# A change to a kernel

A Trainium2 kernel in raw Bass. Each change is traced through the code before it is run; then its result is given, and at the end why.

## The inputs

From the reference program:

~~~python
D_MODEL = 1024
BATCH = 1
SEQ = 512
DEPTH = 2
HEAD_DIM = 64
N_Q_HEADS = 8
N_KV_HEADS = 2
GQA_GROUP = N_Q_HEADS // N_KV_HEADS
ATTN_WIDTH = N_Q_HEADS * HEAD_DIM
KV_WIDTH = N_KV_HEADS * HEAD_DIM
N_CONV_GROUPS = 8
CONV_WIDTH = N_CONV_GROUPS * HEAD_DIM
MIX_WIDTH = ATTN_WIDTH + CONV_WIDTH
CONV_K = 3
WINDOW = 128
BLOCK = 128
D_FF = 2816
NORM_EPS = 1e-6
Q_END = ATTN_WIDTH
K_END = Q_END + KV_WIDTH
V_END = K_END + KV_WIDTH
CB_END = V_END + CONV_WIDTH
CC_END = CB_END + CONV_WIDTH
CH_END = CC_END + CONV_WIDTH
IN_WIDTH = CH_END
DEPTH_2 = 1
CONV_CH = D_MODEL // 2
CONV_WIDTH_2 = 31
MLA_HEADS = 8
QK_NOPE = D_MODEL // 16
QK_ROPE = D_MODEL // 32
V_DIM = D_MODEL // 16
Q_LORA = 3 * D_MODEL // 8
KV_LORA = D_MODEL // 4
N_BRANCH = 2
IN_COLS = 2 * CONV_CH + Q_LORA + KV_LORA + QK_ROPE + N_BRANCH * D_MODEL
MEM_LEN = 256
X_HEADS = 4
X_HEAD_DIM = D_MODEL // 8
D_FF_2 = 4 * D_MODEL
Q_BLOCK = 128
ROPE_THETA = 10000.0
EPS = 1e-6
_drawn_inputs = setup_inputs
def setup_inputs(seed=0):
    out = dict(first_inputs(seed))
    for name, value in second_inputs(seed + 1).items():
        if name != "x":
            out[name + "_2"] = value
    return out
def setup_inputs(seed=0):
    import zlib
    import numpy as np
    out = dict(_drawn_inputs(seed))
    spreads = {}
    factors = {'attn_sink': 4.452,
     'norm_mix_g_2': 6.8,
     'conv_b_2': 4.358,
     'conv_ln_g_2': 7.323,
     'conv_ln_b_2': 8.0,
     'q_norm_g_2': 8.0,
     'kv_norm_g_2': 8.0,
     'norm_xattn_g_2': 8.0,
     'norm_mem_g_2': 8.0,
     'norm_mlp_g_2': 10.12,
     'final_norm_g_2': 8.003}
    for name, (base, spread) in spreads.items():
        noise = np.random.default_rng([zlib.crc32(name.encode()), seed]).standard_normal(out[name].shape)
        drawn = base * np.exp(spread * noise) if base else spread * noise
        out[name] = __import__('jax').numpy.asarray(drawn.astype(out[name].dtype))
    for name, factor in factors.items():
        out[name] = (out[name] * factor).astype(out[name].dtype)
    return out
~~~

## The kernel

This version passes the check below. Parts that the changes do not touch are left out, as marked.

~~~python
from collections import namedtuple
from contextlib import ExitStack
import concourse.bass as bass
from concourse import mybir
P = 128
ALU = mybir.AluOpType
ACT = mybir.ActivationFunctionType
AX = mybir.AxisListType
F32 = mybir.dt.float32
F32R = mybir.dt.float32r
ds = bass.ds
RING = 4
AHEAD = 3
UNIT = 8 * P
LANDED = 64
MASKED = 1e30
def build(nc, t, out):
    S, D = t["x"].shape[1:]
    L, _, FF = t["ffn1_wg"].shape
    KC = D // P
    TB = S // P
    FC = FF // P
    EPS = 1e-6
# ... lines 24 to 27 left out
    CC = CW // P
# ... lines 29 to 37 left out
    QC, KVC = QL // P, KVL // P
# ... lines 39 to 45 left out
    FP = FF2 // P // 2
# ... lines 47 to 54 left out
    QT = S // 2
# ... lines 56 to 63 left out
        for grp, (f0, f1) in enumerate(groups[1:]):
# ... lines 65 to 79 left out
    MGROUPS = [(0, 6), (6, 12), (12, 18), (18, 24), (24, 2 * FP)]
    MFAST = (2 * FP - MPLAIN) // 2
# ... lines 82 to 86 left out
    with ctx:
        def sem(name):
            return ctx.enter_context(nc.semaphore(name))
        LINE, ROW = 64, 512
        base = (nc.sbuf_base + LINE - 1) // LINE * LINE
        at = [base]
# ... lines 93 to 100 left out
        ones = sb("ones", P)
# ... lines 102 to 104 left out
        fin = sb("fin", 2 * TB)
        aligned(4 * S)
        x = sb("x", KC * S)
        X_AT = at[0]
# ... lines 109 to 111 left out
        whi = sb("whi", RING * UNIT, F32R)
        wlo = sb("wlo", RING * UNIT, F32R)
        P2_AT = at[0]
        inv = sb("inv", S)
        acc = sb("acc", S)
# ... lines 117 to 122 left out
        gains = sb("gains", 13 * KC)
# ... lines 124 to 143 left out
        tmp = [sb(f"tmp{i}", S) for i in range(4)]
# ... lines 145 to 167 left out
        at[0] = region
# ... lines 169 to 171 left out
        at[0] = region
# ... lines 173 to 185 left out
        assert at[0] <= top, (at[0] - top)
        at[0] = region
        gate_a = sb("gate_a", KC * S)
        latf = sb("latf", (QC + KVC) * S, off=at[0])
        a2h = sb("a2h", CC * S, F32R)
        a2l = sb("a2l", CC * S, F32R)
        sq7 = sb("sq7", KC * S, off=at[0])
# ... lines 193 to 196 left out
        gate_d = sb("gate_d", (QC + KVC) * S, off=at[0])
        lath = sb("lath", (QC + KVC) * S, F32R)
        chi = sb("chi", CC * S, F32R, off=at[0])
        latl = sb("latl", (QC + KVC) * S, F32R)
        zpad = sb("zpad", CC * ZW)
        clo = sb("clo", CC * S, F32R, off=at[0])
        zc = sb("zc", CC * S)
        lsq = sb("lsq", (QC + KVC) * S, off=at[0])
# ... lines 205 to 208 left out
        assert at[0] <= nc.sbuf_usable_end, (at[0], nc.sbuf_usable_end)
        gate = [gate_a[:, i * S:(i + 1) * S] for i in range(KC)] + [gate_b8[:, :]] \
            + [zpad[:, i * ZW + PADZ:(i + 1) * ZW] for i in (0, 2)] + [gate_d[:, i * S:(i + 1) * S] for i in range(5)]
        at[0] = x.manual_sbuf_range[0]
        v2st = sb("v2st", 2 * TB * S, F32R)
        v2_half = lambda i, e: v2st[:, 2 * i * S:2 * (i + 1) * S].rearrange("p (h n) -> p h n", n=P)[:, :, e * HD:(e + 1) * HD]
        mgh, mgl = xhi, xlo
        at[0] = X_AT
# ... lines 217 to 219 left out
        at[0] = region
        xbh = sb("xbh", KC * S, F32R)
        xbl = sb("xbl", KC * S, F32R)
        memr = sb("memr", MB * D)
        mscr = sb("mscr", MB * D, off=at[0])
# ... lines 225 to 232 left out
        assert at[0] <= nc.sbuf_usable_end, (at[0], nc.sbuf_usable_end)
        at[0] = region
        a3h = sb("a3h", H3 * S, F32R)
        a3l = sb("a3l", H3 * S, F32R)
        at[0] = region
        at[0] = top
        xg = sb("xg", KC * S, off=X_AT)
        at[0] = region + 2 * FP * S * 4
        assert at[0] + 2 * KC * S * 2 <= nc.sbuf_usable_end, at[0]
        yout = sb("yout", 2 * TB * 512, off=at[0])
        bank = [ctx.enter_context(nc.psum_tensor(f"bank{i}", [P, 512], F32)) for i in range(3)]
        psS = ctx.enter_context(nc.psum_tensor("psS", [P, 1024], F32))
        psT = ctx.enter_context(nc.psum_tensor("psT", [P, 1024], F32))
        psO = ctx.enter_context(nc.psum_tensor("psO", [P, 512], F32))
        gate_b = [bank[0], psS[:, 0:512]]
        up_b = [bank[1], bank[2]]
# ... lines 249 to 255 stand in the diff
        v3_b = [bank[0], bank[1]]
        tap_b = bank[2][:, :]
# ... lines 258 to 264 stand in the diff
        s_hi = sem("weights_hi_ready")
        s_split = sem("weights_split")
        s_used = sem("weights_used")
        s_first = sem("first_params_landed")
        s_par2 = sem("params2_landed")
        s_rows = sem("param_rows_turned")
        s_gn = sem("params_in_columns")
# ... lines 272 to 276 left out
        s_x = sem("x_ready")
# ... lines 278 to 281 left out
        s_ss = sem("sum_of_squares")
        s_var = sem("variance_ready")
        s_rt = sem("root_ready")
# ... lines 285 to 390 left out
        d_oh = sem("cross_out_hi_ready")
        d_ol = sem("cross_out_lo_ready")
        m_r = sem("mlp_relu_done")
        m_sq = sem("mlp_squared")
        m_hi = sem("mlp_hi_ready")
        m_lo = sem("mlp_lo_ready")
        s_o = sem("out_scaled")
# ... lines 398 to 403 stand in the diff
        k_xh = sem("x_quarter_sums_hi_ready")
        k_xl = sem("x_quarter_sums_lo_ready")
        k_t = sem("weight_sums_made")
        k_h = sem("corner_weights_hi_ready")
        k_lo = sem("fast_weights_lo_ready")
        k_pe = sem("fast_product_done")
        k_sn = sem("fast_partial_copied")
# ... lines 411 to 431 left out
        C_XO = C_X3 + len(ORDER3)
        C_MLP = C_XO + KC // 2
        WINDOWS_AT = MPLAIN + 1
        MLAST_AT = WINDOWS_AT + 4 * MFAST
        assert (C_MLP + WINDOWS_AT) % RING == 0
        FIRST_G, FIRST_ADD = sum(net.fast for net in NETS), 2 * L * ADDS
        FINAL1, LATQ, LATKV, FIRSTN, LNVAR, XATTN, MLPN, FINAL2 = range(3 * L, 3 * L + 8)
        SUM7, SUMQ, SUMKV, SUMLN = range(FINAL1 + 1, FINAL1 + 5)
        G67, GX, GM, G6, GF, GMEM, G7 = range(3 * L, 3 * L + 7)
# ... lines 441 to 458 left out
        early = [bank[0][:, :], bank[1][:, :], down_b[0], down_b[1], bank[2][:, :],
                 bank[0][:, :], bank[1][:, :], down_b[0], down_b[1], bank[0][:, :]]
        bank_of = dict(zip(FRONT, early))
        bank_of[("hq", 0)], bank_of[("hk", 0)] = bank[1][:, :], down_b[1]
        bank_of[("a", 2)], bank_of[("g", 2)] = bank[0][:, :], down_b[0]
# ... lines 464 to 469 left out
        def hidden(tile):
            s = tile % MHT
            if s < HT:
                return chunk(hhi, s), chunk(hlo, s)
            return ((hid12h[:, :], hid12l[:, :]), (hid13h[:, :], hid13l[:, :]))[s - HT]
        mlp_tiles = lambda grp: MGROUPS[grp][1] - MGROUPS[grp][0]
# ... lines 476 to 478 left out
        def slot(c):
            return c % RING
        def wcols(buf, c, k, n=P):
            a = slot(c) * UNIT + k * P
            return buf[:, a:a + n]
        def chunk(buf, c, lo=0, n=S):
            return buf[:, c * S + lo:c * S + lo + n]
# ... lines 486 to 492 stand in the diff
            cs = slice(i * (D // 2), (i + 1) * (D // 2))
            eng.dma_start(xin[:, :].rearrange("p (i d) -> p i d", i=TB)[:, :, cs],
                          t["x"].rearrange("o (i p) d -> p (o i) d", p=P)[:, :, cs]).then_inc(s_xin[i], 16)
        def unit_of(kind, i):
            return C_IN + ORDER.index((kind, i))
        def cross_unit(kind, i):
# ... lines 499 to 509 left out
        def _(sp):
            def slot_free(c, q):
                sp.wait_ge(s_split, q + (c + 1))
            def dst(c, k0, k1):
                a = slot(c) * UNIT
                return raw[:, a + k0 * P:a + k1 * P].rearrange("p (k n) -> p k n", n=P)
# ... lines 516 to 518 left out
            def cols(w, l, k0, k1, j0):
                v = w[ds(l, 1), k0 * P:k1 * P, ds(j0, P)]
                return v.rearrange("o (k p) n -> p (o k) n", p=P)
            def ffn(c0, q0, l, nf, wg, wu, wd):
                net = NETS[nf]
                PLAIN, FAST, GROUPS, SIDES, LAST_AT = net.plain, net.fast, net.groups, net.sides, net.last_at
                def down_rows(u, grp, m):
                    load(c0 + u, q0, cols(wd, l, GROUPS[grp][0], GROUPS[grp][1], m * P))
                def side_rows(w, i):
# ... lines 528 to 532 left out
                    for grp, m in chunks:
                        ks = [k for g_, m_, k in unit if m_ == m]
                        k0 = GROUPS[grp][0] + ks[0]
                        sp.dma_start(dst(c, at_k, at_k + len(ks)), cols(wd, l, k0, k0 + len(ks), m * P)
# ... lines 537 to 597 left out
            first = {"a": A0, "g": GT0, "q": CQ0, "kv": CKV0, "gate": GL0}
            vw = t["w_ukv_2"][0].rearrange("(k p) (h t n) -> p k h t n", p=P, t=2, n=HD)
            for j, (kind, i) in enumerate(ORDER):
                c = C_IN + j
                if kind in first:
                    load(c, 0, c2(w, 0, KC, first[kind] + i * P))
                    if (kind, i) == ("kv", 1):
                        sp.wait_ge(s_x, (FINAL1 + 1) * KC)
# ... lines 606 to 661 left out
            def mlp_side_rows(w, i):
# ... lines 663 to 666 left out
                for j, (grp, m) in enumerate(chunks):
                    ks = [k for g_, m_, k in MSIDES[w, i] if (g_, m_) == (grp, m)]
                    k0 = MGROUPS[grp][0] + ks[0]
# ... lines 670 to 684 left out
            for i in range(TB):
                for hf in range(2):
                    sp.wait_ge(s_oc[hf], i + 1)
                sp.dma_start(ov[:, i, :], yout[:, i * D:(i + 1) * D]).then_inc(s_out[i % 2], 16)
            for i in range(2):
                sp.wait_ge(s_out[i], 16 * TB // 2)
        @block.tensor
        def _(pe):
            def unit(c, q, dest, tiles, rhs_hi, rhs_lo, start=True, stop=True, ready=None):
                pe.wait_ge(s_split, q + (c + 1 + RING))
# ... lines 695 to 767 left out
            def ffn(c0, q0, N, nf, sum_at):
# ... lines 769 to 856 left out
                def last_down(m, k0, k1):
                    n, f0 = tiles_in(-1), GROUPS[-1][0]
# ... lines 859 to 879 left out
            def scores(l, s):
                blk, g = s // 2, s % 2
                n = P if blk == 0 else 2 * P
                k0 = max(blk - 1, 0) * P
# ... lines 884 to 1010 left out
            def project(h, part):
                c = unit_of("head", h)
                dest, k0, n, l0 = (bank_of[("hq", h)], 0, QC, 0) if part == "q" else (bank_of[("hk", h)], QC, KVC, QC)
# ... lines 1014 to 1218 left out
            def cross_v(j):
                c = cross_unit("v", j)
                pe.wait_ge(s_split, c + 1 + RING)
# ... lines 1222 to 1255 left out
            def cross_out(m, heads):
                c, i = C_XO + m // 2, m % 2
                pe.wait_ge(s_split, c + 1 + RING)
# ... lines 1259 to 1269 left out
            pe.wait_ge(s_sq, (FINAL1 + 2) * KC)
            pe.matmul(psO[:, :], ones[:, :], acc[:, :], start=True, stop=True).then_inc(s_ss, 1)
            cross_q(0, lambda k: pe.wait_ge(s_xl, (FINAL1 + 1) * KC + k + 1))
# ... lines 1273 to 1314 left out
            def mlp_sum():
                pe.wait_ge(s_sq, (FINAL1 + 3) * KC)
                pe.matmul(psO[:, :], ones[:, :], acc[:, :], start=True, stop=True).then_inc(s_ss, 1)
# ... lines 1318 to 1329 left out
            def mlp_side(w, i):
                for j, (grp, m, k) in enumerate(MSIDES[w, i]):
# ... lines 1332 to 1336 left out
                    if m == 0:
                        pe.wait_ge(m_lo, MGROUPS[grp][0] + k + 1)
                    a, dest = (2 * i + 1) * UNIT + j * P, side_b[r % 3]
                    hh, hl = hidden(MGROUPS[grp][0] + k)
                    pe.matmul(dest, whi[:, a:a + P], hh, start=k == 0, stop=False)
                    pe.matmul(dest, whi[:, a:a + P], hl, start=False, stop=False)
                    mm = pe.matmul(dest, wlo[:, a:a + P], hh, start=False, stop=k == mlp_tiles(grp) - 1)
                return mm
            def mlp_window(w):
                c, g = C_MLP + WINDOWS_AT + 4 * w, FIRST_G + w
                bank_a, bank_c, bank_d = bank[0][:, :], bank[1][:, :], psT[:, 0:S]
# ... lines 1348 to 1360 left out
                mlp_terms(bank_a, whi, wlo, 0, mlp_summed(1), False, True).then_inc(k_pe, 1)
# ... lines 1362 to 1365 left out
                mlp_terms(bank_c, whi, wlo, S, mlp_summed(0), True, True).then_inc(s_used, 1)
                pe.wait_ge(k_lo, 4 * g + 4)
                pe.wait_ge(k_sn, SN_AT(w) + 2)
                mlp_terms(bank_a, whi, wlo, 2 * UNIT, mlp_summed(2), False, True).then_inc(k_pe, 1)
# ... lines 1370 to 1372 left out
                mlp_terms(bank_a, whi, wlo, 2 * UNIT + S, mlp_corner(4, QT), False, True).then_inc(s_used, 1)
                pe.wait_ge(s_split, c + 3 + RING)
                pe.wait_ge(k_ev, EV_AT(w) + 3)
                mlp_terms(bank_c, dwh, dwl, 0, mlp_summed(3), False, True).then_inc(k_pe, 1)
                pe.wait_ge(s_split, c + 4 + RING)
                mlp_side(w, 1).then_inc(s_used, 1)
            def mlp_last(m, k0, k1):
                c, (f0, f1) = C_MLP + MLAST_AT + m, MGROUPS[-1]
                for k in range(k0, k1):
                    hh, hl = hidden(f0 + k)
                    pe.matmul(down_b[m % 2], wcols(whi, c, k), hh, start=k == 0, stop=False)
                    pe.matmul(down_b[m % 2], wcols(whi, c, k), hl, start=False, stop=False)
                    mm = pe.matmul(down_b[m % 2], wcols(wlo, c, k), hh, start=False, stop=k == f1 - f0 - 1)
                if k1 == f1 - f0:
                    mm.then_inc(s_used, 1)
            for f in range(MPLAIN):
                if f == 0:
                    two_units_by_terms(C_MLP, mlp_b, FINAL1 + 2, mlp_sum)
                elif f >= 2:
                    if f >= 4:
                        pe.wait_ge(m_r, f - 3)
                    unit(C_MLP + f, 0, mlp_b[f % 4], KC, *xk())
            pe.wait_ge(s_split, C_MLP + MPLAIN + 1 + RING)
            mlp_side(-1, 1).then_inc(s_used, 1)
            for w in range(MFAST):
                mlp_window(w)
            n = mlp_tiles(-1)
            pe.wait_ge(k_ev, EV_AT(MFAST) - 6)
            pe.wait_ge(k_xa, FIRST_ADD + (len(MGROUPS) - 1) * KC - 2)
            for k0, k1 in ((0, n - 1), (n - 1, n)):
                pe.wait_ge(m_lo, MGROUPS[-1][0] + k1)
# ... lines 1404 to 1433 stand in the diff
            def split(c, q, tiles=8):
                act.wait_ge(landed[slot(c)], q * (LANDED // RING) + LANDED * (c // RING + 1))
                if q + c >= RING:
                    act.wait_ge(s_used, q + (c - RING + 1))
                if HEAD_TILES.get(q + c) == QC + KVC:
                    act.wait_ge(s_kw, 16 * (sorted(HEAD_TILES).index(c) // 2 + 1))
                a, n = slot(c) * UNIT, HEAD_TILES.get(q + c, tiles) * P
                act.activation(whi[:, a:a + n], raw[:, a:a + n], ACT.Copy).then_inc(s_hi, 1)
            def root(N, dest=inv, v=var):
                act.wait_ge(s_var, N + 1)
                act.activation(dest[:, :], v[:, :], ACT.Abs_reciprocal_sqrt).then_inc(s_rt, 1)
            def squares_hi(N):
                act.wait_ge(s_sq, N * KC + KC)
                act.activation(acch[:, :], acc[:, :], ACT.Copy).then_inc(s_nh, 1)
            def x_hi(N, m, dest=xhi):
                act.wait_ge(s_x, N * KC + m + 1)
                act.activation(dest[:, ds(m * S, S)], x[:, ds(m * S, S)], ACT.Copy,
                               scale=gains[:, ds(N * KC + m, 1)]).then_inc(s_xh, 1)
            def ffn(c0, q0, N, nf):
# ... lines 1453 to 1465 left out
                def sums_hi(j, i):
                    c, g = c0 + 4 * (PLAIN + j), G0 + j
                    if i:
                        act.wait_ge(s_split, q0 + c + 1 + RING)
# ... lines 1470 to 1495 left out
                def gained(i):
                    act.wait_ge(k_xs, 16 * nf + 4 * i)
                    for h in range(2):
                        m = i + 4 * h
                        e = act.activation(xg2[:, h * S:(h + 1) * S], chunk(x, m), ACT.Copy, scale=gains[:, ds(N * KC + m, 1)])
                    e.then_inc(k_xg, 1)
                def quarters_hi(i):
                    act.wait_ge(k_xs, 16 * nf + 4 * i + 4)
                    act.activation(xsh[:, i * 4 * QT:(i + 1) * 4 * QT], xsum[:, :], ACT.Copy).then_inc(k_xh, 1)
# ... lines 1505 to 1530 left out
                def fast_window(w):
# ... lines 1532 to 1538 left out
                    act.activation(part[0][:, 0:QT], bank[0][:, 0:QT], ACT.Copy).then_inc(k_sn, 1)
# ... lines 1540 to 1547 left out
                    act.activation(part_f[0][:, :], bank[0][:, 0:QT], ACT.Copy).then_inc(k_sn, 1)
# ... lines 1549 to 1551 left out
                    act.activation(part[1][:, 0:QT], bank[0][:, 0:QT], ACT.Copy).then_inc(k_sn, 1)
# ... lines 1553 to 1571 left out
                for m in range(KC):
                    ahead(LAST_AT + m + AHEAD)
                    x_hi(N + 1, m)
                    if m == 0:
                        act.activation(acc[:, :], chunk(x, m), ACT.Square).then_inc(s_sq, 1)
# ... lines 1577 to 1580 left out
            def mix(l, q, N):
# ... lines 1582 to 1591 left out
                for i in range(5):
# ... lines 1593 to 1595 left out
                    if i == 2:
                        act.wait_ge(s_vt, l + 1)
                        act.activation(vhi[:, :], psT[:, 0:S], ACT.Copy).then_inc(s_vh, 1)
# ... lines 1599 to 1611 left out
                for u in range(3 * CC + 1):
                    if 0 <= u - 3 < STEPS1:
# ... lines 1614 to 1617 left out
                        act.activation(yhi[rows, 0:4 * S].rearrange("p (c n) -> p c n", c=4)[:, :, blk * P:(blk + 1) * P],
                                       psO[rows, :].rearrange("p (c n) -> p c n", c=4), ACT.Copy).then_inc(a_oh, 1)
                    if 0 <= u - 2 < STEPS1:
# ... lines 1621 to 1623 left out
                        act.activation(pthi[:, 0:n], psT[:, 0:n], ACT.Copy).then_inc(a_th, 1)
# ... lines 1625 to 1634 left out
                    if u % 3 == 0 and u >= 3:
                        i = u // 3 - 1
                        act.wait_ge(c_u, l * CC + i + 1)
                        act.activation(cy[i % 2][:, :], upad[i % 2][:, 2:2 + S], ACT.Copy,
                                       scale=cw1[:, ds(l * (3 * CC) + 2 * CC + i, 1)]).then_inc(c_t2, 1)
# ... lines 1640 to 1695 left out
            for m in range(KC):
                act.activation(chunk(sq7, m), chunk(x, m), ACT.Square,
                               scale=gains[:, G6 * KC + m:G6 * KC + m + 1]).then_inc(s_q7, 1)
# ... lines 1699 to 1747 left out
            def scaled_hi(k):
# ... lines 1749 to 1753 left out
                act.activation(chunk(xhi, k), chunk(gate_a, k), ACT.Copy,
                               scale=gains[:, FINAL1 * KC + k:FINAL1 * KC + k + 1]).then_inc(s_xsh, 1)
# ... lines 1756 to 1826 left out
            for s in range(SLOTS):
# ... lines 1828 to 1855 left out
                if s == LN_Y:
                    for i in range(CC):
                        z = chunk(zc, i)
                        act.wait_ge(s_ly, i + 1)
                        act.activation(z, z, ACT.Silu, bias=cvec[:, 2 * CC + i:2 * CC + i + 1],
                                       scale=cvec[:, CC + i:CC + i + 1]).then_inc(s_lc, 1)
# ... lines 1862 to 1867 left out
                if s >= 2:
# ... lines 1869 to 1872 left out
                    act.activation(chunk(a2h, hh // 2)[rows].rearrange("p (i n) -> p i n", n=P)[:, i1:i2 + 1:i2 - i1, :],
                                   psO[0:HD, 0:2 * P].rearrange("p (i n) -> p i n", n=P), ACT.Copy).then_inc(a_oh, 1)
# ... lines 1875 to 1877 left out
                if 1 <= s <= MLA_STEPS:
                    act.wait_ge(a_tt, ATT1 + s)
                    act.activation(pt2h[:, :], psT[:, 0:(TB + 1) * P], ACT.Copy).then_inc(a_th, 1)
# ... lines 1881 to 1883 left out
            for m in range(KC):
                split(C_MRG + m + AHEAD, 0)
                act.wait_ge(s_mg, m + 1)
                act.activation(chunk(mgh, m), tmp[2 + m % 2][:, :], ACT.Copy, scale=0.5).then_inc(s_mgh, 1)
            for m in range(KC):
                split(C_OUT + m + AHEAD, 0)
                if m == 0:
# ... lines 1891 to 1896 left out
                    act.activation(st2[:, 20:22], st2[:, 18:20], ACT.Sqrt).then_inc(s_vh, 1)
                if m in (3, 6):
                    r = m // 6
                    act.wait_ge(s_vt, L + r + 1)
                    for i in range(4):
                        cc = 4 * r + i
                        act.activation(mth[:, cc * ML:(cc + 1) * ML], psS[:, i * ML:(i + 1) * ML], ACT.Copy,
                                       scale=gains[:, GMEM * KC + cc:GMEM * KC + cc + 1]).then_inc(s_mh, 1)
# ... lines 1905 to 1921 left out
            def cross_hi(h):
                act.wait_ge(d_tt, h + 1)
                act.activation(pt3h[h % 2][:, :], psT[:, :], ACT.Copy).then_inc(d_th, 1)
            def cross_head_out(h):
                act.wait_ge(d_pv, h + 1)
                act.activation(chunk(a3h, h), psO[:, :], ACT.Copy).then_inc(d_oh, 1)
# ... lines 1928 to 1964 left out
            def cross_square(m):
                if m >= 2:
                    act.wait_ge(s_sq, (FINAL1 + 2) * KC + max(m - 1, 2))
# ... lines 1968 to 1984 left out
            def mlp_sums_hi(j, i):
                c, g = C_MLP + WINDOWS_AT + 4 * j, FIRST_G + j
                if i:
                    act.wait_ge(s_split, c + 1 + RING)
# ... lines 1989 to 2003 left out
            def mlp_ahead(u):
                if u == MPLAIN:
                    split(C_MLP + u, 0, len(MSIDES[-1, 1]))
                elif u < MLAST_AT + KC:
                    split(C_MLP + u, 0)
            def mlp_gained(i):
                act.wait_ge(k_xs, 16 * (2 * L) + 4 * i)
                for h in range(2):
                    m = i + 4 * h
                    e = act.activation(xg2[:, h * S:(h + 1) * S], chunk(x, m), ACT.Copy,
                                       scale=gains[:, (FINAL1 + 2) * KC + m:(FINAL1 + 2) * KC + m + 1])
                e.then_inc(k_xg, 1)
            def mlp_quarters_hi(i):
                act.wait_ge(k_xs, 16 * (2 * L) + 4 * i + 4)
                act.activation(xsh[:, i * 4 * QT:(i + 1) * 4 * QT], xsum[:, :], ACT.Copy).then_inc(k_xh, 1)
            def mlp_square(f, src, dest):
# ... lines 2020 to 2022 left out
                act.activation(hidden(f)[0], dest[:, :], ACT.Copy).then_inc(m_hi, 1)
            def mlp_window(w):
# ... lines 2025 to 2044 left out
                else:
                    for j in range(AHEAD - 1):
                        mlp_ahead(MLAST_AT + j)
                act.wait_ge(s_used, C_MLP + WINDOWS_AT + 4 * w + 3)
                act.wait_ge(k_ev, EV_AT(w) + 4)
                act.activation(part[1][:, 0:QT], bank[0][:, QT:S], ACT.Copy).then_inc(k_sn, 1)
                if on:
                    mlp_sums_hi(w + 1, 1)
                else:
                    mlp_ahead(MLAST_AT + AHEAD - 1)
# ... lines 2055 to 2066 left out
                    mlp_quarters_hi(MLP_QUARTERS_AT[f])
            mlp_corner_hi(0)
            mlp_square(MPLAIN - 2, tmp[0], tmp[2])
            mlp_sums_hi(0, 0)
            mlp_whole_hi(0, 0)
            mlp_square(MPLAIN - 1, tmp[1], tmp[3])
            mlp_sums_hi(0, 1)
# ... lines 2074 to 2091 stand in the diff
                dve.wait_ge(s_hi, q + c + 1)
                a, n = slot(c) * UNIT, HEAD_TILES.get(q + c, tiles) * P
                dve.tensor_tensor(wlo[:, a:a + n], raw[:, a:a + n], whi[:, a:a + n].bitcast(F32),
                                  ALU.subtract).then_inc(s_split, 1)
            def variance(N, total, n, sums=None, v=var):
                dve.wait_ge(s_ss, (N if sums is None else sums) + 1)
                dve.tensor_scalar(v[:, :], total, 1.0 / n, EPS, ALU.mult, ALU.add).then_inc(s_var, 1)
            def inverse(N, dest=inv):
                variance(N, psO[:, :], D)
                newton(N, dest)
            def newton(N, dest, v=var):
                dve.wait_ge(s_rt, N + 1)
# ... lines 2104 to 2109 left out
            def squares_lo(N):
                dve.wait_ge(s_nh, N)
                dve.tensor_tensor(accl[:, :], acc[:, :], acch[:, :].bitcast(F32), ALU.subtract).then_inc(s_nl, 1)
            def x_lo(N, m, lo=xlo, hi=xhi):
                dve.wait_ge(s_xh, N * KC + m + 1)
                dve.scalar_tensor_tensor(lo[:, ds(m * S, S)], x[:, ds(m * S, S)], gains[:, ds(N * KC + m, 1)],
                                         hi[:, ds(m * S, S)].bitcast(F32), ALU.mult, ALU.subtract).then_inc(s_xl, 1)
            def ffn(c0, q0, N, nf):
# ... lines 2118 to 2122 left out
                quarter = [slice(0, QT), slice(QT, S)]
# ... lines 2124 to 2129 left out
                def weight_sums(j):
# ... lines 2131 to 2134 left out
                    first = raw[:, 0:2 * UNIT].rearrange("p (u n) -> p u n", u=2)[:, :, 0:S]
                    dve.tensor_tensor(tw[:, S:3 * S].rearrange("p (u n) -> p u n", u=2),
                                      raw[:, UNIT:2 * UNIT].rearrange("p (u n) -> p u n", u=2), first, ALU.subtract).then_inc(k_t, 1)
# ... lines 2138 to 2140 left out
                    dve.tensor_tensor(tw[:, 3 * S:4 * S], raw[:, S:UNIT], tw[:, 0:S], ALU.subtract).then_inc(s_split, 1)
                def sums_lo(j, i):
                    dve.wait_ge(s_hi, q0 + c0 + 4 * (PLAIN + j) + 1 + 2 * i)
                    a = 2 * i * UNIT
                    dve.tensor_tensor(wlo[:, a:a + UNIT], tw[:, i * UNIT:(i + 1) * UNIT], whi[:, a:a + UNIT].bitcast(F32),
                                      ALU.subtract).then_inc(k_lo, 1)
                def whole_lo(j, i):
                    dve.wait_ge(s_hi, q0 + c0 + 4 * (PLAIN + j) + 2 + 2 * i)
                    a, b_, n = (2 * i + 1) * UNIT, (2 + i) * UNIT, side_cols(j, i)
                    dve.tensor_tensor(wlo[:, a:a + n], raw[:, b_:b_ + n], whi[:, a:a + n].bitcast(F32),
                                      ALU.subtract).then_inc(s_split if i else k_lo, 1)
                def last_lo(j):
                    dve.wait_ge(k_h, 2 * (G0 + j) + 2)
                    dve.tensor_tensor(dwl[:, :], raw[:, UNIT + S:2 * UNIT], dwh[:, :].bitcast(F32), ALU.subtract).then_inc(s_split, 2)
# ... lines 2155 to 2221 left out
                def fast_window(w):
# ... lines 2223 to 2230 left out
                    dve.tensor_tensor(tmp[1][:, t1], psT[:, 0:QT], part[0][:, 0:QT], ALU.add).then_inc(k_ev, 1)
# ... lines 2232 to 2241 left out
                    dve.tensor_tensor(tmp[3][:, t2], bank[1][:, 0:QT], part[1][:, 0:QT], ALU.add).then_inc(k_ev, 1)
# ... lines 2243 to 2248 left out
                    dve.tensor_tensor(tmp[1][:, t2], bank[0][:, 0:QT], inv[:, t2], ALU.mult).then_inc(k_ev, 1)
# ... lines 2250 to 2256 left out
                    dve.tensor_tensor(tmp[3][:, t1], bank[1][:, 0:QT], part_f[0][:, :], ALU.add).then_inc(k_ev, 1)
# ... lines 2258 to 2270 left out
                for m in range(KC):
                    ahead(LAST_AT + m + AHEAD)
                    dve.wait_ge(s_used, q0 + c0 + LAST_AT + m + 1)
                    dve.scalar_tensor_tensor(chunk(x, m), down_b[m % 2], 0.5, chunk(x, m), ALU.mult, ALU.add).then_inc(s_x, 1)
                    x_lo(N + 1, m)
                    if m:
                        dve.wait_ge(s_sqm, N * (KC - 1) + m)
                        dve.wait_ge(s_sq, (N + 1) * KC + m)
                        dve.tensor_tensor(acc[:, :], acc[:, :], tmp[m % 2][:, :], ALU.add).then_inc(s_sq, 1)
# ... lines 2280 to 2750 left out
            def cross_lo(h):
                dve.wait_ge(d_th, h + 1)
                dve.tensor_tensor(pt3l[h % 2][:, :], psT[:, :], pt3h[h % 2][:, :].bitcast(F32), ALU.subtract).then_inc(d_tl, 1)
            def cross_head_out(h):
                dve.wait_ge(d_oh, h + 1)
                dve.tensor_tensor(chunk(a3l, h), psO[:, :], chunk(a3h, h).bitcast(F32), ALU.subtract).then_inc(d_ol, 1)
# ... lines 2757 to 2801 left out
            def cross_add(j):
                for i in range(2):
# ... lines 2804 to 2808 left out
                    dve.tensor_tensor(chunk(x, m), xo_b[m], chunk(x, m), ALU.add).then_inc(s_x, 1)
# ... lines 2810 to 2828 left out
            def mlp_weight_sums(j):
                c, g = C_MLP + WINDOWS_AT + 4 * j + 1, FIRST_G + j
                dve.wait_ge(landed[slot(c)], LANDED * (c // RING + 1))
                first = raw[:, 0:2 * UNIT].rearrange("p (u n) -> p u n", u=2)[:, :, 0:S]
                dve.tensor_tensor(tw[:, S:3 * S].rearrange("p (u n) -> p u n", u=2),
                                  raw[:, UNIT:2 * UNIT].rearrange("p (u n) -> p u n", u=2), first, ALU.subtract).then_inc(k_t, 1)
# ... lines 2835 to 2837 left out
                dve.tensor_tensor(tw[:, 3 * S:4 * S], raw[:, S:UNIT], tw[:, 0:S], ALU.subtract).then_inc(s_split, 1)
            def mlp_sums_lo(j, i):
                dve.wait_ge(s_hi, C_MLP + WINDOWS_AT + 4 * j + 1 + 2 * i)
# ... lines 2841 to 2843 left out
            def mlp_whole_lo(j, i):
                dve.wait_ge(s_hi, C_MLP + WINDOWS_AT + 4 * j + 2 + 2 * i)
                a, b_, n = (2 * i + 1) * UNIT, (2 + i) * UNIT, len(MSIDES[j, i]) * P
                dve.tensor_tensor(wlo[:, a:a + n], raw[:, b_:b_ + n], whi[:, a:a + n].bitcast(F32),
                                  ALU.subtract).then_inc(s_split if i else k_lo, 1)
            def mlp_last_lo(j):
                dve.wait_ge(k_h, 2 * (FIRST_G + j) + 2)
                dve.tensor_tensor(dwl[:, :], raw[:, UNIT + S:2 * UNIT], dwh[:, :].bitcast(F32), ALU.subtract).then_inc(s_split, 2)
# ... lines 2852 to 2872 left out
            def mlp_side_adds(w, i):
                ends = mlp_side_ends(w, i)
                if ends:
                    dve.wait_ge(s_used, C_MLP + WINDOWS_AT + 4 * w + 2 + 2 * i)
                for grp, m in ends:
                    dve.tensor_tensor(chunk(x, m), side_b[(grp * KC + m) % 3], chunk(x, m), ALU.add).then_inc(k_xa, 1)
            def mlp_hidden_lo(f, full):
                dve.wait_ge(m_hi, f + 1)
                hh, hl = hidden(f)
                dve.tensor_tensor(hl, full[:, :], hh.bitcast(F32), ALU.subtract).then_inc(m_lo, 1)
            def mlp_window(w):
# ... lines 2884 to 2889 left out
                dve.tensor_tensor(part[0][:, :], psT[:, 0:S], part[0][:, :], ALU.add).then_inc(k_ev, 1)
# ... lines 2891 to 2898 left out
                else:
                    mlp_ahead(MLAST_AT)
# ... lines 2901 to 2908 left out
                else:
                    mlp_ahead(MLAST_AT + 1)
                dve.wait_ge(s_used, c + 3)
                dve.wait_ge(k_sn, SN_AT(w) + 4)
                dve.tensor_tensor(tmp[1][:, t2], bank[0][:, 0:QT], part[1][:, t1], ALU.add).then_inc(k_ev, 1)
# ... lines 2914 to 2917 left out
                else:
                    mlp_ahead(MLAST_AT + 2)
# ... lines 2920 to 2929 left out
            def mlp_relu(f):
                dve.wait_ge(s_used, C_MLP + f + 1)
# ... lines 2932 to 2947 left out
            mlp_hidden_lo(MPLAIN - 2, tmp[2])
            mlp_whole_lo(0, 0)
            mlp_sums_lo(0, 1)
            mlp_last_lo(0)
            mlp_hidden_lo(MPLAIN - 1, tmp[3])
            for w in range(MFAST):
                mlp_window(w)
# ... lines 2955 to 2983 stand in the diff
                r = N if r is None else r
                for m in range(n):
                    pool.wait_ge(s_x, N * KC + m + 1)
                    xm = chunk(x, m)
                    if m == 0:
                        pool.tensor_tensor(acc[:, :], xm, xm, ALU.mult).then_inc(s_sq, 1)
                        continue
# ... lines 2991 to 2993 left out
                    pool.tensor_tensor(acc[:, :], acc[:, :], sqt[:, :], ALU.add).then_inc(s_sq, 1)
# ... lines 2995 to 3039 left out
            pool.tensor_tensor(acc[:, :], chunk(sq0, 0), chunk(sq0, 1), ALU.add).then_inc(s_sq, 2)
            for m in range(2, 4):
                pool.wait_ge(s_q7, m + 1)
                pool.wait_ge(s_sq, m)
                pool.tensor_tensor(acc[:, :], acc[:, :], chunk(sq0, m), ALU.add).then_inc(s_sq, 1)
# ... lines 3045 to 3057 left out
            for cst in (C1, C2, C3):
                pool.wait_ge(s_ro, step)
                pool.tensor_scalar(acc[64:128, :], n, -cst, None, ALU.mult).then_inc(s_ro, 1)
                pool.wait_ge(s_ro, step + 1)
                pool.tensor_tensor(r, r, acc[64:128, :], ALU.add).then_inc(s_ro, 1)
# ... lines 3063 to 3076 left out
            pool.wait_ge(s_x, (FINAL1 + 1) * KC)
# ... lines 3078 to 3083 left out
            pool.wait_ge(s_inv, FINAL1 + 1)
# ... lines 3085 to 3087 left out
            def adds(share):
                for a in range(added[0], added[0] + share):
# ... lines 3090 to 3093 left out
                    pool.tensor_tensor(chunk(zc, i), chunk(zc, i), (acc, sqt)[a % 2][:, :], ALU.add).then_inc(s_pa, 1)
# ... lines 3095 to 3097 left out
            for s in range(SLOTS):
# ... lines 3099 to 3114 left out
                if s == LN_VAR + 1:
                    pool.wait_ge(s_inv, LNVAR + 1)
                    for i in range(CC):
                        pool.tensor_tensor(chunk(zc, i), chunk(zc, i), acc[:, :], ALU.mult).then_inc(s_ly, 1)
            squares(FINAL1 + 1)
            for h in range(H3):
# ... lines 3121 to 3123 left out
                pool.tensor_tensor(a, a, st[:, pc + 8:pc + 12].unsqueeze(2).to_broadcast([P, TB, ML]), ALU.mult).then_inc(d_pr, 1)
            r = FINAL1 + 2
            for m in range(1, KC):
                pool.wait_ge(s_sqm, (r - 1) * (KC - 1) + m + 1)
                if m == 1:
                    pool.tensor_tensor(acc[:, :], tmp[2][:, :], tmp[3][:, :], ALU.add).then_inc(s_sq, 2)
                    continue
                pool.wait_ge(s_sq, r * KC + m)
                pool.tensor_tensor(acc[:, :], acc[:, :], tmp[2 + m % 2][:, :], ALU.add).then_inc(s_sq, 1)
# ... lines 3133 to 3154 left out
~~~

## The check

Each version is built for the chip and then run in the instruction-level simulator with its race detector on. The run must end, and the outputs must be finite and agree with the reference within bounds. A version can fail by a data race, a semaphore race, a deadlock, NaN or inf, wrong values, a read of memory that it has not written, or a refusal by the build. The simulator fills memory that was never written with NaN and refuses most reads of bytes that still belong to an earlier tile. The race detector takes semaphore waits and drains, with what follows from them, as order. Queue order serves between TensorE's matmuls and transposes, except in the row-tile case below; on another engine it does not order a compute instruction's write after an earlier compute instruction's read, whatever the distance. It also counts as data races, when nothing orders them, two engines on one PSUM bank and 32-partition quadrant, reads included; two matmuls from different row tiles of one tiling mode into one bank and quadrant; and two Pool instructions in which different Q7 cores both read or both write the same 16 partitions, the cores being counted from each operand's start partition. A wait on an engine's compute instruction covers its earlier compute instructions. Most reads of SBUF or PSUM bytes last written under another tensor's name are refused, padding included.

## Change 1, to the kernel above

~~~diff
--- before.py
+++ after.py
@@ -249,7 +249,7 @@
         down_b = [psT[:, 0:512], psT[:, 512:1024]]
         wo_b = down_b + [psO[:, :]]
         side_b = [psS[:, 0:512], psS[:, 512:1024], down_b[1]]
-        out_b = [bank[0][:, :], bank[1][:, :], bank[2][:, :], psS[:, 0:512], psS[:, 512:1024]] + down_b + [psO[:, :]]
+        out_b = [bank[0][:, :], bank[1][:, :], bank[2][:, :], psS[:, 0:512], down_b[0], psS[:, 512:1024], down_b[1], psO[:, :]]
         xo_b = [bank[0][:, :], bank[1][:, :], bank[2][:, :], psS[:, 0:512]] + down_b + [psS[:, 512:1024], psO[:, :]]
         q3_b = [bank[2], bank[0], bank[1], bank[2]]
         k3_b = [bank[0], bank[1], bank[2], bank[0]]
@@ -258,7 +258,7 @@
         x_b = down_b + [psO[:, :], psS[:, 512:1024], bank[1][:, :], bank[2][:, :], psS[:, 0:512], down_b[0]]
         v2_b = [psS[:, 0:512], psS[:, 512:1024], psO[:, :], down_b[0]]
         mg_b, mc_b = [bank[2][:, :], bank[1][:, :]], [psS[:, 0:512], bank[0][:, :]]
-        sum_b = [psS[:, 0:1], psS[:, 512:513], psT[:, 0:1], psO[:, 0:1]]
+        sum_b = [bank[2][:, 0:1], bank[2][:, 1:2], psS[:, 0:1], psO[:, 0:1]]
         def b(ap):
             return ap[:, :] if not isinstance(ap, bass.AP) else ap
         landed = [sem(f"landed{i}") for i in range(RING)]
@@ -398,6 +398,7 @@
         s_ot = sem("out_transposed")
         s_oc = [sem(f"out_scaled_by_{e}") for e in ("vector", "scalar")]
         s_fv = sem("final_variance_step")
+        s_half = sem("last_unit_half_done")
         k_xa = sem("ffn_group_added")
         k_xg = sem("x_with_gain_ready")
         k_xs = sem("x_quarter_sums_made")
@@ -486,7 +487,7 @@
         PAR1, PAR2 = 6, 11
         GN0, GN1, GN2 = 2, 6, 11
         FIRST = (0, 4, 6)
-        TURNED = [(0, 0), (0, 1), (0, 2), (1, 0), (1, 1), (1, 2), (0, 3), (1, 3)]
+        TURNED = [(0, 0), (0, 1), (1, 0), (1, 1), (0, 2), (1, 2), (0, 3), (1, 3)]
         NROW1, NROW2 = 9 * KC - KC + 3 * CC * L, 4 * KC + 3 * CC + QC + KVC
         ln_sq = (tmp[2], tmp[3], acc, sqt)
         def x_half(eng, i):
@@ -1404,30 +1405,57 @@
                 for m in range(2):
                     pe.wait_ge(s_split, C_MLP + MLAST_AT + m + 1 + RING)
                     mlp_last(m, k0, k1)
-            for m in range(2, KC):
+            for m in range(2, KC - 1):
                 pe.wait_ge(s_x, (FINAL1 + 3) * KC + m - 1)
                 pe.wait_ge(s_split, C_MLP + MLAST_AT + m + 1 + RING)
                 mlp_last(m, 0, n)
+            def mlp_last_half(t0, k0, k1):
+                c, f0 = C_MLP + MLAST_AT + KC - 1, MGROUPS[-1][0]
+                for k in range(k0, k1):
+                    hh, hl = (a[:, t0:t0 + QT] for a in hidden(f0 + k))
+                    dest = down_b[(KC - 1) % 2][:, t0:t0 + QT]
+                    pe.matmul(dest, wcols(whi, c, k), hh, start=k == 0, stop=False)
+                    pe.matmul(dest, wcols(whi, c, k), hl, start=False, stop=False)
+                    mm = pe.matmul(dest, wcols(wlo, c, k), hh, start=False, stop=k == n - 1)
+                return mm
+            def square_sum(j, a, first):
+                return pe.matmul(sum_b[j], a[:, j * P:(j + 1) * P], ones[:, 0:1], start=first, stop=not first)
             def turn_out(hf, i):
                 for c in range(4):
                     m = 4 * hf + c
                     mm = pe.transpose(out_b[hf * TB + i][:, c * P:(c + 1) * P],
                                       xg[:, m * S + i * P:m * S + (i + 1) * P], ident[:, :])
                 mm.then_inc(s_ot, 1)
+            pe.wait_ge(s_x, (FINAL1 + 3) * KC + KC - 2)
+            pe.wait_ge(s_split, C_MLP + MLAST_AT + KC + RING)
+            mlp_last_half(0, 0, n).then_inc(s_half, 1)
+            mlp_last_half(QT, 0, n // 2)
             pe.wait_ge(s_sq, (FINAL1 + 4) * KC - 1)
-            for j in range(TB):
-                pe.matmul(sum_b[j], acc[:, j * P:(j + 1) * P], ones[:, 0:1], start=True, stop=False)
+            for j in (2, 3):
+                square_sum(j, acc, True)
+            pe.wait_ge(s_fv, 2)
+            for j in (0, 1):
+                square_sum(j, acc, True)
+                mm = square_sum(j, tmp[0], False)
+            mm.then_inc(s_ss, 1)
+            mlp_last_half(QT, n // 2, n).then_inc(s_used, 1)
             pe.wait_ge(s_o, 4)
             for hf, i in TURNED[:2]:
                 turn_out(hf, i)
-            pe.wait_ge(s_fv, 1)
-            for j in range(TB):
-                mm = pe.matmul(sum_b[j], tmp[0][:, j * P:(j + 1) * P], ones[:, 0:1], start=False, stop=True)
+            pe.wait_ge(s_fv, 8)
+            for j in (2, 3):
+                mm = square_sum(j, tmp[0], False)
             mm.then_inc(s_ss, 1)
-            turn_out(*TURNED[2])
+            pe.wait_ge(s_x, (FINAL1 + 3) * KC + KC - 1)
             pe.wait_ge(s_o, KC)
-            pe.wait_ge(s_fv, 2)
-            for hf, i in TURNED[3:]:
+            for hf, i in TURNED[2:4]:
+                turn_out(hf, i)
+            pe.wait_ge(s_fv, 3)
+            turn_out(*TURNED[4])
+            pe.wait_ge(s_o, KC + 1)
+            turn_out(*TURNED[5])
+            pe.wait_ge(s_fv, 9)
+            for hf, i in TURNED[6:]:
                 turn_out(hf, i)
         @block.scalar
         def _(act):
@@ -2074,18 +2102,33 @@
             mlp_last_hi(0)
             for w in range(MFAST):
                 mlp_window(w)
+            def with_gain(m, t0=0, w=S):
+                act.activation(chunk(xg, m, t0, w), chunk(x, m, t0, w), ACT.Copy,
+                               scale=gains[:, GF * KC + m:GF * KC + m + 1]).then_inc(s_o, 1)
             for m in range(KC):
                 mlp_ahead(MLAST_AT + m + AHEAD)
-                act.wait_ge(s_x, (FINAL1 + 3) * KC + m + 1)
-                act.activation(chunk(xg, m), chunk(x, m), ACT.Copy,
-                               scale=gains[:, GF * KC + m:GF * KC + m + 1]).then_inc(s_o, 1)
-            act.wait_ge(s_fv, 2)
-            act.activation(fin[:, TB:2 * TB], fin[:, 0:TB], ACT.Sqrt).then_inc(s_rt, 1)
-            act.wait_ge(s_fv, 6)
-            for i in range(TB):
+                if m < KC - 1:
+                    act.wait_ge(s_x, (FINAL1 + 3) * KC + m + 1)
+                    with_gain(m)
+            def final_root(h):
+                act.wait_ge(s_fv, (3, 9)[h])
+                act.activation(fin[:, TB + 2 * h:TB + 2 * h + 2], fin[:, 2 * h:2 * h + 2], ACT.Sqrt).then_inc(s_rt, 1)
+            def written(i):
                 act.wait_ge(s_ot, TURNED.index((1, i)) + 1)
                 act.activation(yout[:, i * D + 512:(i + 1) * D], out_b[TB + i], ACT.Copy,
                                scale=fin[:, TB + i:TB + i + 1]).then_inc(s_oc[1], 1)
+            act.wait_ge(s_fv, 1)
+            with_gain(KC - 1, 0, QT)
+            final_root(0)
+            act.wait_ge(s_x, (FINAL1 + 4) * KC)
+            with_gain(KC - 1, QT, QT)
+            act.wait_ge(s_fv, 7)
+            written(0)
+            final_root(1)
+            written(1)
+            act.wait_ge(s_fv, 13)
+            written(2)
+            written(3)
         @block.vector
         def _(dve):
             def split(c, q, tiles=8):
@@ -2955,29 +2998,50 @@
             mlp_side_adds(MFAST - 1, 1)
             for m in range(KC):
                 mlp_ahead(MLAST_AT + m + AHEAD)
-                dve.wait_ge(s_used, C_MLP + MLAST_AT + m + 1)
-                dve.tensor_tensor(chunk(x, m), down_b[m % 2], chunk(x, m), ALU.add).then_inc(s_x, 1)
-            x7 = chunk(x, KC - 1)
-            dve.wait_ge(s_x, (FINAL1 + 4) * KC)
-            dve.tensor_tensor(tmp[0][:, :], x7, x7, ALU.mult).then_inc(s_fv, 1)
-            v, y = fin[:, 0:TB], fin[:, TB:2 * TB]
-            dve.wait_ge(s_ss, FINAL2 + 1)
-            dve.tensor_scalar(v[:, 0:2], psS[:, :].rearrange("p (a n) -> p a n", a=2)[:, :, 0], 1.0 / D, EPS, ALU.mult, ALU.add)
-            dve.tensor_scalar(v[:, 2:3], sum_b[2], 1.0 / D, EPS, ALU.mult, ALU.add)
-            dve.tensor_scalar(v[:, 3:4], sum_b[3], 1.0 / D, EPS, ALU.mult, ALU.add).then_inc(s_fv, 1)
-            dve.wait_ge(s_rt, FINAL2 + 1)
-            dve.reciprocal(y, y).then_inc(s_fv, 1)
-            dve.wait_ge(s_fv, 3)
-            dve.tensor_tensor(v, v, y, ALU.mult).then_inc(s_fv, 1)
-            dve.wait_ge(s_fv, 4)
-            dve.scalar_tensor_tensor(v, v, -0.5, y, ALU.mult, ALU.mult).then_inc(s_fv, 1)
-            dve.wait_ge(s_fv, 5)
-            dve.scalar_tensor_tensor(y, v, 1.5, y, ALU.add, ALU.mult).then_inc(s_fv, 1)
-            dve.wait_ge(s_fv, 6)
-            for i in range(TB):
+                if m < KC - 1:
+                    dve.wait_ge(s_used, C_MLP + MLAST_AT + m + 1)
+                    dve.tensor_tensor(chunk(x, m), down_b[m % 2], chunk(x, m), ALU.add).then_inc(s_x, 1)
+            def last_added(t0):
+                x7 = chunk(x, KC - 1, t0, QT)
+                return dve.tensor_tensor(x7, down_b[(KC - 1) % 2][:, t0:t0 + QT], x7, ALU.add)
+            def last_squared(t0):
+                x7 = chunk(x, KC - 1, t0, QT)
+                dve.tensor_tensor(tmp[0][:, t0:t0 + QT], x7, x7, ALU.mult).then_inc(s_fv, 1)
+            def final_inverse(h):
+                v, y, at = fin[:, 2 * h:2 * h + 2], fin[:, TB + 2 * h:TB + 2 * h + 2], (3, 9)[h]
+                dve.wait_ge(s_rt, FINAL2 + 1 + h)
+                dve.reciprocal(y, y).then_inc(s_fv, 1)
+                dve.wait_ge(s_fv, at + 1)
+                dve.tensor_tensor(v, v, y, ALU.mult).then_inc(s_fv, 1)
+                dve.wait_ge(s_fv, at + 2)
+                dve.scalar_tensor_tensor(v, v, -0.5, y, ALU.mult, ALU.mult).then_inc(s_fv, 1)
+                dve.wait_ge(s_fv, at + 3)
+                dve.scalar_tensor_tensor(y, v, 1.5, y, ALU.add, ALU.mult).then_inc(s_fv, 1)
+            def written(i):
                 dve.wait_ge(s_ot, TURNED.index((0, i)) + 1)
                 dve.tensor_scalar(yout[:, i * D:i * D + 512], out_b[i], fin[:, TB + i:TB + i + 1], None,
                                   ALU.mult).then_inc(s_oc[0], 1)
+            dve.wait_ge(s_half, 1)
+            last_added(0).then_inc(s_fv, 1)
+            dve.wait_ge(s_fv, 1)
+            last_squared(0)
+            dve.wait_ge(s_ss, FINAL2 + 1)
+            dve.tensor_scalar(fin[:, 0:2], bank[2][:, 0:2], 1.0 / D, EPS, ALU.mult, ALU.add).then_inc(s_fv, 1)
+            final_inverse(0)
+            dve.wait_ge(s_used, C_MLP + MLAST_AT + KC)
+            last_added(QT).then_inc(s_x, 1)
+            dve.wait_ge(s_x, (FINAL1 + 4) * KC)
+            last_squared(QT)
+            dve.wait_ge(s_fv, 8)
+            written(0)
+            written(1)
+            dve.wait_ge(s_ss, FINAL2 + 2)
+            dve.tensor_scalar(fin[:, 2:3], sum_b[2], 1.0 / D, EPS, ALU.mult, ALU.add)
+            dve.tensor_scalar(fin[:, 3:4], sum_b[3], 1.0 / D, EPS, ALU.mult, ALU.add).then_inc(s_fv, 1)
+            final_inverse(1)
+            dve.wait_ge(s_fv, 13)
+            written(2)
+            written(3)
         @block.gpsimd
         def _(pool):
             def squares(N, r=None, n=KC, more=0):
~~~

### Trace

1. The diff, hunk by hunk.
 - `out_b`: new order bank0, bank1, bank2, psS low, down_b[0], psS high, down_b[1], psO.
 - `sum_b`: two columns of bank[2], one of psS low, one of psO.
 - New semaphore `s_half`; `TURNED` is reordered.
 - PE tail: unit 7 of the last down product is cut into column halves by `mlp_last_half`. Square sums are cut into blocks 0, 1 and 2, 3, and transposes are interleaved.
 - Scalar tail: `with_gain` by halves, `final_root` twice, `written` per block.
 - Vector tail: `last_added`, `last_squared` and `final_inverse` per half, touching `fin`, `tmp[0]`, x chunk 7 and `s_fv`.

2. Sizes. S = 512, KC = 8, TB = 4, QT = 256. D_FF_2 = 4096 gives FP = 16, so MGROUPS[-1] is (24, 32) and n = 8, n // 2 = 4. For m = 7, `down_b[(KC - 1) % 2]` is down_b[1] = psT[:, 512:1024], 512 fp32 per partition, or 2 KiB: exactly one PSUM bank. Both QT halves lie in that bank, at columns 0 to 255 and 256 to 511.

3. Do the `s_fv` counts agree? Vector increments run: last_added(0) gives 1, last_squared(0) gives 2, variance 0/1 gives 3, final_inverse(0) gives 4 to 7, last_squared(QT) gives 8, variance 2/3 gives 9, final_inverse(1) gives 10 to 13. Inside final_inverse the waits are at+1 to at+3, that is 4, 5, 6 and 10, 11, 12, each met by the preceding step. The caller waits for 8 (covering 7) and for 13 before `written`. All increments come from one engine, so no wait can be met by a different increment.

4. Can the tail deadlock? PE first needs `s_x` with seven adds counted up to m = 6, issued before the Vector tail. It then raises `s_half`, and Vector raises `s_fv` to 2. PE needs `s_sq` at (FINAL1+4)*KC - 1 from the sum over chunks 0 to 6, as before. It raises `s_ss` once, then `s_used`. Vector takes `s_ss` FINAL2+1; Scalar makes `s_o` 8 at `s_fv` 1 and the root at 3. Vector finishes the inverse, adds the second half at `s_used`, and reaches 8. PE's `s_o` 4 is early, and after `s_fv` 8 it raises `s_ss` to FINAL2+2. Vector's written(0) and written(1) need `s_ot` 1 and 2, which PE gives before its wait for 8. Scalar's written(0) needs `s_ot` 3, available once PE passes `s_o` 8. PE's `s_o` 9 follows the second-half gain. No cycle appears.

5. Do the transposes land in free banks? (0,0) and (0,1) use bank0 and bank1. (1,0) uses down_b[0], whose last reader is the m = 6 add, covered by `pe.wait_ge(s_x, (FINAL1 + 3) * KC + KC - 1)`. (1,1) uses psS high. (0,2) uses bank2 after `s_fv` 3, when Vector has read sums 0 and 1. (1,2) uses down_b[1] after `s_o` 9, which follows the second-half add through `s_x`. The last two, psS low and psO, come after `s_fv` 9. Those orders hold.

6. Are the transposed sources ready? Blocks i = 0, 1 with hf = 1 read xg chunk 7 columns 0 to 255, complete at `s_o` 8. Blocks 2 and 3 read columns 256 to 511, complete at `s_o` 9. Scalar's first half waits for `s_fv` 1, the add of those columns.

7. Accumulation bits. `square_sum(0, acc, True)`, then `square_sum(0, tmp[0], False)`, then the same pair for j = 1 in bank2. The Trainium skill's PSUM page says a first matmul clears bits over the whole bank but leaves data alone; j = 0 is finished by then, so its sum stands. Sums 2 and 3 sit in psS low and psO, with no other start there before they close. For down_b[1], the k = 0 start of the second half clears the bits of the first half, which is already complete at k = 7. The second half stays open across matmuls in other banks and resumes at k = 4 with bits still set. Values are sound.

8. `fin` columns: Vector writes 0:2, the root writes 4:6, and h = 1 uses 2:4 and 6:8. `written` reads fin[:, 4 + i]. `tmp[0]` columns 0:256 are written before PE's wait for 2, and columns 256:512 before its wait for 8. Every byte has its writer.

9. Who touches down_b[1] while Vector adds the first half? PE issues:
 `mlp_last_half(0, 0, n).then_inc(s_half, 1)`
 `mlp_last_half(QT, 0, n // 2)`
 Nothing stands between them. The second call is 4 tiles times 3 matmuls, twelve writes to psT columns 768 to 1023. Vector does `dve.wait_ge(s_half, 1)` and then `last_added(0)`, which reads psT columns 512 to 767. Does anything hold PE back, or Vector? PE's next waits are `s_sq` and `s_fv` 2, and both come after the twelve matmuls. Vector's only wait is `s_half` 1, raised by the last first-half matmul, which precedes the twelve. So the twelve writes and the read are unordered.

10. Does disjointness of columns save it? The Trainium skill's PSUM page says a TensorE write against a VectorE read of one bank and quadrant collides even at disjoint columns, and that guarding must go by bank and quadrant, not by address. The check counts that pair as a data race, reads included. Both operands cover all 128 partitions, so all four quadrants are shared. The later part, `mlp_last_half(QT, n // 2, n)`, is safe because `s_fv` 2 follows the first add; only the k = 0 to 3 part is exposed.

11. Is Scalar in the same bank then? It reads x and gains in SBUF only, so it adds no second conflict. `last_added(QT)` waits for the final `s_used`, so it is ordered too.

12. Weighing. Semaphore counts, progress, values and bank reuse all hold. The one fault is the unguarded pair on down_b[1]: twelve PE matmuls immediately behind `s_half` against Vector's first-half add. No wait orders it on any schedule, so a detector working from waits should report it whatever the timing. The forecast is a data race in the form of a PSUM bank conflict.

Verdict before the run: it fails with a data race (chance of passing: 4 in 100).

### Result

The version failed with a data race.

~~~text
PsumBankConflict: PSUM bank conflict (core 0): DVE READ(psT) and the earlier PE WRITE(psT) both use PSUM bank 6, partitions 0-31, and nothing orders them: the earlier instruction is PE instruction #14140 and engine DVE is only synchronized with PE instructions through #14128.
Prior Instruction I-17805 :  PE Matmult out=[dt.float32@psT_set+768:[[1024, 128], [1, 256]]] in=[dt.float32r@hid13h_91_set+256:[[512, 128], [1, 256]], dt.float32r@wlo_59_set+3456:[[4096, 128], [1, 128]]] start_tensor_calc=False stop_tensor_calc=False tile_size=(128, 128) tile_position=(0, 0) 
Current Instruction I-28320 : DVE TensorTensor wait:S[last_unit_half_done]>=1 out=[dt.float32@x_55_set+3584:[[4096, 128], [1, 256]]] in=[dt.float32@psT_set+512:[[1024, 128], [1, 256]], dt.float32@x_55_set+3584:[[4096, 128], [1, 256]]] op=AluOpType.add  update:S[final_variance_step]++1
~~~

## Trying a fix

Step 9 found this fault: PE write #14140 at `psT_set+768` against DVE's read at `psT_set+512`, bank 6, with `S[last_unit_half_done]>=1` covering PE only through #14128. The halves need separate banks; another wait would give up the overlap. `psS` high is unused until (1,1), after `s_fv` 8.

~~~diff
--- before.py
+++ after.py
@@ -1414,5 +1414,5 @@
                 for k in range(k0, k1):
                     hh, hl = (a[:, t0:t0 + QT] for a in hidden(f0 + k))
-                    dest = down_b[(KC - 1) % 2][:, t0:t0 + QT]
+                    dest = (psS if t0 else psT)[:, S + t0:S + t0 + QT]
                     pe.matmul(dest, wcols(whi, c, k), hh, start=k == 0, stop=False)
                     pe.matmul(dest, wcols(whi, c, k), hl, start=False, stop=False)
@@ -3004,5 +3004,5 @@
             def last_added(t0):
                 x7 = chunk(x, KC - 1, t0, QT)
-                return dve.tensor_tensor(x7, down_b[(KC - 1) % 2][:, t0:t0 + QT], x7, ALU.add)
+                return dve.tensor_tensor(x7, (psS if t0 else psT)[:, S + t0:S + t0 + QT], x7, ALU.add)
             def last_squared(t0):
                 x7 = chunk(x, KC - 1, t0, QT)
~~~

The first half stays in `psT` 512 to 767 and the second uses `psS` 768 to 1023 for both writer and reader, so no bank is shared. Older side adds from `psS` high precede the awaited `s_x` adds. Transpose (1,1) follows `s_fv` 8, hence the second add. No count changes. The remaining risk is a hidden overlap: `xg` chunk 7 or `tmp[0]` is now written before PE finishes the last unit, and some placements are left out. Chance of passing: 87 in 100.

The patched version passed the check.

The pass confirms that with the halves in separate banks this pair needs no order, and that nothing the check sees was hidden behind it, with `xg` chunk 7 and `tmp[0]` written early; it was not run on a chip. The patch cures the fault and gives up none of the change. "another wait would give up the overlap" goes too far: a wait for `s_fv` 1 between the two calls would lose only the overlap with the add, not with the square. That every earlier use of `psS` high is over by then rests in part on left-out lines; the pass bears it out.

## Why change 1 failed

The rule is in the check's text and in the Trainium skill's PSUM page: accesses by two engines need order by bank and quadrant, reads included, even at disjoint columns. In the passing kernel before the change, the add waited for `s_used` of the whole unit. A chip would be harmed where the accesses overlap: that page reports `PSUM_COLLISION` with wrong data for reads.

The trace in hindsight. The forecast was right. Steps 9 and 10 decided it.

Step 4 is false in one count: "PE first needs `s_x` with seven adds counted up to m = 6". The first tail wait is `(FINAL1 + 3) * KC + KC - 2`, which is six adds, m = 0 to 5. That suffices for `down_b[1]`, last used by m = 5. The seventh add is asked for later, by the wait that step 5 quotes.

The patched version's pass supports the findings on `s_fv` counts, progress, the square sums and the transposes' order, since it keeps those lines. It does not test step 7's finding on two halves that share `down_b[1]`, since it puts the second half in another bank.

To carry over. When one accumulation is cut into column halves so that another engine can read the first early, check whether both halves share a PSUM bank and which writes follow the first half's increment before any wait on the reader.
